# A change to a kernel

A Trainium2 kernel in raw Bass. Each change is traced through the code before it is run; then its result is given, and at the end why.

## The inputs

From the reference program:

~~~python
D_MODEL = 1024
BATCH = 1
SEQ = 512
DEPTH = 2
DEC_BATCH = 8
DEC_SEQ = 8
PAST_LEN = 4096
PAGE_SIZE = 128
D_PLE = 256
D_FF = 2816
D_HALF = D_MODEL // 2
H_A = 4
DK_A = D_HALF // H_A
DV_A = D_HALF // H_A
H_B = 4
DK_B = D_HALF // 2 // H_B
DV_B = D_HALF // H_B
GLA_RANK = 16
GLA_GATE_NORM = 16.0
H_C = 4
DK_C = D_MODEL // H_C
DV_C = 2 * D_MODEL // H_C
ROPE_THETA = 10000.0
CHUNK = 64
EPS = 1e-6
N_AB_LAYERS = (DEPTH + 1) // 2
N_RET_LAYERS = DEPTH // 2
AB_SIZES = (H_A * DK_A, H_A * DK_A, H_A * DV_A, H_A * DV_A,
            H_B * DK_B, H_B * DK_B, H_B * DV_B, GLA_RANK, H_B * DV_B)
RET_SIZES = (H_C * DK_C, H_C * DK_C, H_C * DV_C, H_C * DV_C)
kernel_name = "hgrn2_gla_retnet_macaron_step"
F32 = jnp.float32
_drawn_inputs = setup_inputs
def setup_inputs(seed: int = 0) -> dict:
    key = jax.random.key(seed)
    ks = iter(jax.random.split(key, 40))
    def nrm(shape, scale):
        return jax.random.normal(next(ks), shape, F32) * scale
    def gain(shape):
        return 1.0 + nrm(shape, 0.02)
    d_ab_in = sum(AB_SIZES)
    d_ret_in = sum(RET_SIZES)
    return {
        "x_prompt": nrm((BATCH, SEQ, D_MODEL), 1.0),
        "x_sample": nrm((DEC_BATCH, DEC_SEQ, D_MODEL), 1.0),
        "state_hgrn": nrm((N_AB_LAYERS, DEC_BATCH, H_A, DK_A, DV_A), 0.5),
        "state_gla": nrm((N_AB_LAYERS, DEC_BATCH, H_B, DK_B, DV_B), 0.5),
        "state_ret": nrm((N_RET_LAYERS, DEC_BATCH, H_C, DK_C, DV_C), 0.5),
        "p_prompt": nrm((DEPTH, BATCH, SEQ, D_PLE), 1.0),
        "p_sample": nrm((DEPTH, DEC_BATCH, DEC_SEQ, D_PLE), 1.0),
        "norm_ffn1": gain((DEPTH, D_MODEL)),
        "ffn1_w_in": nrm((DEPTH, D_MODEL, 2 * D_FF), D_MODEL ** -0.5),
        "ffn1_w_out": nrm((DEPTH, D_FF, D_MODEL), D_FF ** -0.5),
        "norm_mix": gain((DEPTH, D_MODEL)),
        "ab_w_in": nrm((N_AB_LAYERS, D_MODEL, d_ab_in), D_MODEL ** -0.5),
        "ab_w_gk2": nrm((N_AB_LAYERS, GLA_RANK, H_B * DK_B), GLA_RANK ** -0.5),
        "ab_b_gk": nrm((N_AB_LAYERS, H_B * DK_B), 0.1),
        "hgrn_lb_logits": nrm((N_AB_LAYERS + 1, H_A * DK_A), 0.5),
        "ab_gn_hgrn": gain((N_AB_LAYERS, DV_A)),
        "ab_gn_gla": gain((N_AB_LAYERS, DV_B)),
        "ab_w_out": nrm((N_AB_LAYERS, H_A * DV_A + H_B * DV_B, D_MODEL), D_MODEL ** -0.5),
        "ret_w_in": nrm((N_RET_LAYERS, D_MODEL, d_ret_in), D_MODEL ** -0.5),
        "ret_gn": gain((N_RET_LAYERS, DV_C)),
        "ret_w_out": nrm((N_RET_LAYERS, H_C * DV_C, D_MODEL), (H_C * DV_C) ** -0.5),
        "norm_ffn2": gain((DEPTH, D_MODEL)),
        "ffn2_w_in": nrm((DEPTH, D_MODEL, 2 * D_FF), D_MODEL ** -0.5),
        "ffn2_w_out": nrm((DEPTH, D_FF, D_MODEL), D_FF ** -0.5),
        "norm_ple": gain((DEPTH, D_MODEL)),
        "ple_w_gate": nrm((DEPTH, D_MODEL, D_MODEL), D_MODEL ** -0.5),
        "ple_w_proj": nrm((DEPTH, D_PLE, D_MODEL), D_PLE ** -0.5),
        "norm_final": gain((D_MODEL,)),
    }
def setup_inputs(seed=0):
    import zlib
    import numpy as np
    out = dict(_drawn_inputs(seed))
    spreads = {}
    factors = {'norm_ffn1': 3.616,
     'ab_gn_hgrn': 20.274,
     'ab_gn_gla': 20.114,
     'ret_gn': 61.032,
     'norm_ffn2': 5.853,
     'norm_ple': 64.0,
     'norm_final': 9.657}
    for name, (base, spread) in spreads.items():
        noise = np.random.default_rng([zlib.crc32(name.encode()), seed]).standard_normal(out[name].shape)
        drawn = base * np.exp(spread * noise) if base else spread * noise
        out[name] = __import__('jax').numpy.asarray(drawn.astype(out[name].dtype))
    for name, factor in factors.items():
        out[name] = (out[name] * factor).astype(out[name].dtype)
    return out
~~~

## The kernel

This version passes the check below. Parts that the changes do not touch are left out, as marked.

~~~python
import numpy as np
import concourse.bass as bass
import concourse.mybir as mybir
F32 = mybir.dt.float32
F32R = mybir.dt.float32r
I32 = mybir.dt.int32
ALU = mybir.AluOpType
ACT = mybir.ActivationFunctionType
P = 128
D = 1024
NB = D // P
TP, TS = 512, 64
T = TP + TS
TH = T // 2
NBAT, LS = 8, 8
# ... lines 16 to 49 left out
def closes(w):
    return w is not None and w.kind == "in" and (w.j % PART == PART - 1 or w.j == NTILE - 1)
# ... lines 52 to 81 left out
class Lin:
    def __init__(self, c, k=0, i=None, start=0):
        if i is None or isinstance(i, int):
# ... lines 85 to 98 left out
FROM_ONE = ("taken0", "taken1", "o_done", "oss", "orms", "ot", "omixl", "kl", "turned_out",
            "hid_low", "rkv", "rmix", "rnew", "ratt", "rturned_out")
def count(name, n):
    n = n if isinstance(n, Lin) else Lin(n)
    assert n.lowest() >= 0 and (not n.k or n.lowest() > 0 or name in FROM_ONE), name
    return (n + 1 if name in FROM_ONE else n).value()
def two(ap):
    return ap.rearrange("p (a b) -> p a b", a=2)
def build(nc, d, out):
    at = [16512]
    def sb(name, cols, dt=F32, where=None):
        n = int(np.prod(cols)) * 4
        if where is None:
# ... lines 112 to 114 left out
    ps = nc.alloc_psum_tensor("ps", [P, 8, 512], F32)
# ... lines 116 to 191 left out
    gU = sb("gU", [T])
# ... lines 193 to 199 left out
    decay = sb("decay", [2, T])
# ... lines 201 to 204 left out
    S0 = sb("S0", [NBAT, P])
    Sn = sb("Sn", [NBAT, P])
    vm = sb("vm", [2, NBAT, P])
# ... lines 208 to 256 left out
    def S(name):
        if name not in sems:
            sems[name] = nc.alloc_semaphore(name)
        return sems[name]
# ... lines 261 to 308 left out
    def pairs_at(units, c):
        w = units[c - 2] if 2 <= c < len(units) + 2 else None
        if w is None:
# ... lines 312 to 325 left out
    def tail_at(units, c):
        w = units[c - 2] if 2 <= c < len(units) + 2 else None
        if w is None or w.kind != "in" or w.j <= 3 * PART:
# ... lines 329 to 335 left out
    def per_group(name, ns):
        return {"sig": 4 if ns == 1 else 2, "scores": 8 * ns, "picked": 8 * ns, "qu": 8, "kl": 7, "u_up": 7,
                "l_up": 8, "turned": 2 * ns + 4, "turned_out": 2 * ns + 4, "s_step": 3, "S0_in": 16, "S_out": 32,
                "s_new": 1, "orr": 4}.get(name, ns)
# ... lines 340 to 351 left out
    def group_count(name, ns, i, pair, k):
        if ns == 1:
            return Lin(k, per_group(name, 1), i, 1)
        assert name not in ("k_ready", "q_ready")
        return Lin(H * per_group(name, 1) + pair * per_group(name, 2) + k)
    @block.sync
    def _(sp):
# ... lines 359 to 375 left out
        def unit_pieces(w, before):
            if before is None:
# ... lines 378 to 411 left out
    def _(pe):
# ... lines 413 to 423 left out
        def unit(n, u, rhs, K, w0=0, before=None, between=None, ks=None):
# ... lines 425 to 428 left out
            if before is None and between is None:
                product(s, w0, rhs, K, slot).then_inc(S("unit"), 1)
                return
            for k in ks or range(K):
                if before is not None:
# ... lines 434 to 443 left out
                if between is not None and k % 2 == 1:
                    between(k // 2)
# ... lines 446 to 455 left out
        def gated_group(ns, n, u, i, pair, previous_norm, following=True):
            G = lambda name, k: group_count(name, ns, i, pair, k)
            rows = [slice(0, P)] if ns == 1 else [slice(0, 64), slice(64, P)]
            def scores(lev):
# ... lines 460 to 474 left out
                if ns == 2 and lev <= 3:
                    if lev:
                        pe.wait_ge(S("picked"), count("picked", G("picked", 2 * lev)))
                    else:
                        pe.wait_ge(S("turned_out"), count("turned_out", G("turned_out", 0)))
                    sample(0).then_inc(S("first_sample"), 1)
                    pe.wait_ge(S("first_sample"), count("first_sample", 4 * pair + lev + 1))
                    sample(1)
                for s in range(ns):
                    j = lev * ns + s
                    bank = 4 + j % 2
                    if j >= 2:
                        pe.wait_ge(S("picked"), count("picked", G("picked", j - 1)))
# ... lines 488 to 494 left out
                    if ns == 1 and lev <= 3:
                        if j:
                            pe.wait_ge(S("picked"), count("picked", G("picked", j)))
# ... lines 498 to 500 left out
            def free_turn():
                reached = early(pe, count("turned_out", G("turned_out", turn[0])))
                pe.wait_ge(S("ones"), 1)
                pe.wait_ge(S("turned_out"), reached)
                turn[0] += 1
            def turn_tiles(src, prompt):
# ... lines 507 to 512 left out
                last.then_inc(S("turned"), 1)
# ... lines 514 to 518 left out
                if prompt:
                    pe.wait_ge(S("kl"), count("kl", G("kl", 7)))
                turn_tiles(kl[:, 0, :], prompt)
            def state_prompt():
                free_turn()
                for s in range(ns):
                    for c in range(CH):
                        last = nc.tensor.matmul(ps[rows[s], 7, c * P:(c + 1) * P], lhsT=klt[:, c, rows[s]],
                                                rhs=vt[:, s, c, :], start=True, stop=True)
                last.then_inc(S("turned"), 1)
            def state_sample():
                free_turn()
                pe.wait_ge(S("picked"), count("picked", G("picked", 8 * ns)))
                for s in range(ns):
                    pe.wait_ge(S("vm"), count("vm", G("vm", s + 1)))
                    for a in range(2):
                        last = nc.tensor.matmul(ps[rows[s], 6 + a, :], lhsT=klt[0:TS, CH, rows[s]],
                                                rhs=vm[0:TS, s, 4 * a:4 * a + 4, :], start=True, stop=True)
                last.then_inc(S("turned"), 1)
            def outputs(s):
                if s:
                    pe.wait_ge(S("orms"), count("orms", G("orms", s)))
                else:
                    pe.wait_ge(S("qu"), count("qu", G("qu", 8)))
                    pe.wait_ge(S("S0_in"), count("S0_in", G("S0_in", 16)))
                for c in range(CH):
                    t = slice(c * P, (c + 1) * P)
                    last = nc.tensor.matmul(ps[:, 4, t], lhsT=vt[:, s, c, :], rhs=att[:, s, t],
                                            start=True, stop=(c == 0))
                    if c:
                        last = nc.tensor.matmul(ps[:, 4, t], lhsT=St[rows[s], c - 1, :], rhs=qu[rows[s], 0, t],
                                                start=False, stop=True)
                last = nc.tensor.matmul(ps[:, 5, 0:TS], lhsT=vt[0:TS, s, CH, :], rhs=att[0:TS, s, TP:T],
                                        start=True, stop=True, skip_group_check=True)
                if s:
                    last.then_inc(S("own_tokens"), 1)
                    pe.wait_ge(S("own_tokens"), count("own_tokens", pair + 1))
                for b in range(NBAT):
                    t = slice(LS * b, LS * b + LS)
                    last = nc.tensor.matmul(ps[:, 5, t], lhsT=S0[rows[s], b, :],
                                            rhs=qu[rows[s], 0, TP + LS * b:TP + LS * b + LS],
                                            start=False, stop=True, skip_group_check=True)
                last.then_inc(S("o_done"), 1)
            v = lambda s, prompt: (lambda: turn_v(s, u + s, prompt))
            if ns == 1:
                between = {
                    (0, 0): [previous_norm], (0, 2): [lambda: scores(0)], (0, 3): [lambda: scores(1)],
                    (1, 0): [v(0, True), lambda: scores(2)], (1, 1): [v(0, False), lambda: scores(3)],
                    (1, 2): [lambda: scores(4)], (1, 3): [lambda: scores(5)],
                    (2, 0): [lambda: scores(6)], (2, 1): [lambda: scores(7)],
                    (2, 2): [lambda: turn_kl(True)], (2, 3): [lambda: turn_kl(False)],
                    (3, 0): [state_prompt], (3, 1): [state_sample], (3, 2): [lambda: outputs(0)],
                }
            else:
                between = {
                    (0, 0): [previous_norm], (0, 1): [lambda: scores(0)], (0, 3): [lambda: scores(1)],
                    (1, 0): [v(0, True)], (1, 1): [v(0, False)], (1, 2): [lambda: scores(2)],
                    (2, 0): [v(1, True)], (2, 1): [v(1, False)], (2, 2): [lambda: scores(3)],
                    (3, 0): [lambda: scores(4)], (3, 2): [lambda: scores(5)],
                    (4, 0): [lambda: scores(6)], (4, 1): [lambda: scores(7)],
                    (4, 2): [lambda: turn_kl(True)], (4, 3): [lambda: turn_kl(False)],
                    (5, 0): [state_prompt], (5, 1): [state_sample, lambda: outputs(0)],
                    (5, 2): [lambda: head_norm(ns, i, pair, 0)], (5, 3): [lambda: outputs(1)],
                }
            def put_in(k):
                def run(q):
# ... lines 585 to 590 stand in the diff
                for k in range(2 * ns, 2 * ns + 2):
                    unit(n + k, u + k, hin, NB, ks=range(NB - 2), between=put_in(k), before=mixed)
                    put_in(k)(3)
                head_norm(ns, i, pair, 1)
                for block in (NB - 2, NB - 1):
                    for k in range(2 * ns, 2 * ns + 2):
                        unit(n + k, u + k, hin, NB, ks=[block], before=mixed)
        def mixed(k):
            pe.wait_ge(S("omixl"), count("omixl", k + 1))
        def head_norm(ns, i, pair, s):
            pe.wait_ge(S("osq"), count("osq", group_count("osq", ns, i, pair, s + 1)))
            for a in range(2):
                last = nc.tensor.matmul(ps[:, 4 + a, 0:TH], lhsT=ones[:, :],
                                        rhs=hsq[max(s, 0)][:, a * TH:(a + 1) * TH], start=True, stop=True)
            last.then_inc(S("oss"), 1)
        def retention_head(n, u, i, before_last=False, last_head=False):
            R = lambda k, per: Lin(k, per, i)
            def turn_k(kk):
                pe.wait_ge(S("rturned_out"), count("rturned_out", R(kk, 6)))
                if kk == 0:
                    pe.wait_ge(S("rot_k0"), count("rot_k0", R(1, 1)))
                    pe.wait_ge(S("rot_k1"), count("rot_k1", R(1, 1)))
# ... lines 613 to 651 left out
            def old_states(r):
# ... lines 653 to 663 left out
                for kk in range(2):
                    for j in range(4):
                        b = BATCHES[4 * r + j]
                        last = nc.tensor.matmul(ps[32 * j:32 * j + 32, 7, :], lhsT=qd[:, kk, LS * b:LS * b + 32],
# ... lines 668 to 716 left out
            between = {
# ... lines 718 to 732 left out
            def put_in(k):
                def run(q):
                    for step in between.get((k, q), ()):
                        step()
                return run
            for k in range(8 if last_head else 12):
                unit(n + k, u + k, xin, NB, between=put_in(k))
            if last_head:
                projection(n + 8, u + 8, between={
# ... lines 742 to 746 left out
        def projection(n, u, ready=None, between={}):
            for m in range(NB):
                wait = lambda k: pe.wait_ge(S("rmixl"), count("rmixl", ready(k)))
                if m == 0 and ready is None:
                    pe.wait_ge(S("rmixl"), count("rmixl", 4 * (H - 1)))
                unit(n + m // 2, u + m, hin, 4, w0=4 * (m % 2), before=wait if m == 0 and ready else None)
                for step in between.get(m, ()):
                    step()
        def pair_product(w, q, free, reached, ready=None):
# ... lines 756 to 758 left out
            for k in range(w.pairs):
                if ready is not None:
# ... lines 761 to 768 left out
        def blocks_ready(w, units, t):
            f = w.v // N_UNITS
            if w is units[0]:
# ... lines 772 to 783 left out
        def first_unit(norm, n, u, quarter=2):
            def between(q):
                if q == quarter:
                    norm_sum(norm)
            unit(n, u, xin, NB, before=lambda k: pe.wait_ge(S("xl_made"), count("xl_made", NB * norm + k + 1)),
                 between=between)
        pe.wait_ge(S("ones"), count("ones", 1))
        for ph_ in phases:
# ... lines 792 to 820 left out
            elif ph_["kind"] == "ab":
# ... lines 822 to 841 left out
                gated_group(2, n, u, None, 1, lambda: head_norm(2, None, 0, 1), following=False)
# ... lines 843 to 863 left out
    def _(act):
# ... lines 865 to 887 left out
        def gated_group(ns, n, u, i, pair, previous, following):
            G = lambda name, k: group_count(name, ns, i, pair, k)
            rounds = [0]
            def turn_out(dst, prompt):
                rounds[0] += 1
                act.wait_ge(S("turned"), count("turned", G("turned", rounds[0])))
                if prompt:
                    src = ps[:, 7, :].rearrange("p (c k) -> p c k", c=CH)
                    nc.scalar.activation(dst[:, 0:CH, :], src, ACT.Copy).then_inc(S("turned_out"), 1)
                else:
                    nc.scalar.activation(dst[0:TS, CH, :], ps[0:TS, 7, 0:P], ACT.Copy).then_inc(S("turned_out"), 1)
# ... lines 899 to 940 left out
            if following:
                step(2 * ns)
            turn_out(klt, False)
            if following == "hgrn":
# ... lines 945 to 948 left out
            if ns == 2:
                head_root(ns, i, pair, 0)
                output(1)
            if following:
                step(2 * ns + 1)
            if following == "hgrn":
# ... lines 955 to 967 left out
        def decay_exp(p):
            act.wait_ge(S("gk_min"), count("gk_min", p + 1))
            nc.scalar.activation(decay[:, p, :], gkz[p], ACT.Exp, scale=1.0 / 16).then_inc(S("decay"), 1)
# ... lines 971 to 975 left out
        def ffn(norm, n, u, j0, units):
# ... lines 977 to 1015 left out
            def high(w, q):
# ... lines 1017 to 1020 left out
                if w is units[0] and q == 2:
# ... lines 1022 to 1143 left out
        def head_root(ns, i, pair, s):
            G = lambda name, k: group_count(name, ns, i, pair, k)
# ... lines 1146 to 1148 left out
        def heads_high(ns, i, pair, s, heads=None):
            G = lambda name, k: group_count(name, ns, i, pair, k)
            for r in heads or range(ns):
                q = s - ns + 1 + r
                act.wait_ge(S("omix"), count("omix", G("omix", q + 1)))
                dst = hid[0][:, i + q, :] if ns == 1 else hid[0][:, 4 + 2 * pair + q, :]
# ... lines 1155 to 1314 left out
    def _(dve):
# ... lines 1316 to 1327 left out
        def add_to_x(m, u, scale):
            dve.wait_ge(S("unit"), count("unit", u + 1))
            nc.vector.scalar_tensor_tensor(out=two(x[:, m, :]), in0=pair_of(u), scalar=scale, in1=two(x[:, m, :]),
                                           op0=ALU.mult, op1=ALU.add).then_inc(S(f"taken{u.mod(2)}"), 1)
# ... lines 1332 to 1341 left out
        def gated_group(ns, n, u, i, pair, previous, following):
            G = lambda name, k: group_count(name, ns, i, pair, k)
            U = gU[:, :] if ns == 1 else decay[:, pair, :]
            def picked(lev):
                for s in range(ns):
# ... lines 1347 to 1351 left out
                    if lev == 0:
# ... lines 1353 to 1356 left out
                        m = ident[:, :].unsqueeze(1).broadcast_to([P, CH, P])
                        nc.vector.tensor_tensor(dst, src, m, ALU.mult)
                        nc.vector.tensor_tensor(att[0:TS, s, TP:T], smp, ident[0:TS, 0:TS], ALU.mult)\
                            .then_inc(S("picked"), 1)
                        continue
                    dve.wait_ge(S("picked"), count("picked", G("picked", j)))
# ... lines 1363 to 1366 left out
                    m = masks[:, lev - 1, :].rearrange("p (b h) -> p b h", h=h).unsqueeze(1).broadcast_to([P, CH, b, h])
# ... lines 1368 to 1373 left out
                    last.then_inc(S("picked"), 1)
            def level(lev):
# ... lines 1376 to 1384 left out
                nc.vector.tensor_tensor(qu[:, lev % 2, 0:R // 2].rearrange("p (b h) -> p b h", h=h),
                                        left_right(gq[:, 0:R], h)[1], left_right(U[:, 0:R], h)[1], ALU.mult)\
# ... lines 1387 to 1389 left out
                v = U[:, 0:R].rearrange("p (b a h) -> p b a h", a=2, h=h)
                nc.vector.tensor_tensor(v[:, :, 1, :], v[:, :, 1, :],
                                        v[:, :, 0, h - 1:h].broadcast_to([P, R // (2 * h), h]), ALU.mult)\
# ... lines 1393 to 1405 left out
            picked(0)
# ... lines 1407 to 1409 left out
            picked(1)
# ... lines 1411 to 1415 left out
            picked(2)
            invert(2)
            level(4)
            if ns == 2:
                dve.wait_ge(S("turned"), count("turned", G("turned", 2)))
# ... lines 1421 to 1423 left out
                picked(3)
# ... lines 1425 to 1429 left out
                picked(4)
# ... lines 1431 to 1433 left out
                picked(5)
                level(7)
                gated(1)
            else:
                picked(3)
# ... lines 1439 to 1444 left out
                picked(4)
# ... lines 1446 to 1448 left out
                picked(5)
                level(7)
                gated(0)
            picked(6)
            dve.wait_ge(S("scores"), count("scores", G("scores", 7 * ns)))
            dve.wait_ge(S("u_up"), count("u_up", G("u_up", 7)))
            nc.vector.tensor_tensor(qu[:, 0, :], gq[:, :], U, ALU.mult).then_inc(S("qu"), 1)
            picked(7)
            if following:
                split(n + (2 * ns + 2))
                if following == "hgrn":
                    scaled(kz[:, :], u + 2 * ns)
                else:
                    dve.wait_ge(S("kl"), count("kl", G("kl", 7)))
                    scaled(gk[:, :], u + 2 * ns)
            k = 2 * ns + 3
            dve.wait_ge(S("turned"), count("turned", G("turned", k)))
            for c in range(CH):
                src = ps[:, 7, c * P:(c + 1) * P]
                if c == 0:
                    nc.vector.tensor_copy(St[:, 0, :], src).then_inc(S("s_step"), 1)
                    continue
                dve.wait_ge(S("s_step"), count("s_step", G("s_step", c)))
                last = nc.vector.scalar_tensor_tensor(out=St[:, c, :], in0=St[:, c - 1, :],
# ... lines 1473 to 1486 stand in the diff
                split(n + (2 * ns + 3))
                if following == "hgrn":
                    scaled(qz[:, :], u + 2 * ns + 1)
                    queries_ready(i, 1)
                else:
                    dve.wait_ge(S("unit"), count("unit", u + (2 * ns + 2)))
# ... lines 1493 to 1498 stand in the diff
                past(dve, "head_gated", HEAD // 2 * f + k // 2)
                dve.wait_ge(S("unit"), count("unit", u + (k + 1)))
                nc.vector.tensor_tensor(dst[:, :, :], pair_of(u + k), two(rinv[:, :]), ALU.mult)\
                    .then_inc(S(f"taken{(u + k).mod(2)}"), 1)
            def head_gated(t):
                k = u + (2 * t + 1)
                dve.wait_ge(S("head_silu"), HEAD // 2 * f + t + 1)
                past(dve, "hb_low", 45 * f)
                dve.wait_ge(S(f"taken{k.mod(2)}"), count(f"taken{k.mod(2)}", k.div(2) + 1))
                nc.vector.tensor_tensor(hb[:, t // 2, 2 * (t % 2):2 * (t % 2) + 2, :], fa[:, :, :], fb[:, :, :], ALU.mult)\
                    .then_inc(S("head_gated"), 1)
            def x_normed(k):
                past(dve, "xt_low", 2 * KP * f + 2 * k - 2)
                for b in range(2):
                    nc.vector.scalar_tensor_tensor(out=xs[:, k % 2, 2 * b:2 * b + 2, :], in0=two(x[:, 2 * k + b, :]),
                                                   scalar=gains[:, norm, 2 * k + b:2 * k + b + 1], in1=two(rinv[:, :]),
                                                   op0=ALU.mult, op1=ALU.mult).then_inc(S("xn"), 1)
            def x_low(k, sums):
                b, s = (slice(3, 7), slice(4, 8)) if sums else (slice(0, 3), slice(1, 4))
                dve.wait_ge(S("xt_lift"), 2 * KP * f + count_x.index((k, sums)) + 1)
                nc.vector.tensor_tensor(xt[1][:, k, b, :], ps[:, 4:4 + s.stop - s.start, 0:TH], xt[0][:, k, b, :],
# ... lines 1520 to 1522 left out
            def low(w, q):
# ... lines 1524 to 1528 left out
                if w is units[0] and q in (1, 5, 6):
# ... lines 1530 to 1538 left out
            def add_half(w, q, m, a):
# ... lines 1540 to 1543 left out
                nc.vector.scalar_tensor_tensor(out=x_, in0=bank(w, q), scalar=0.5, in1=x_,
                                               op0=ALU.mult, op1=ALU.add).then_inc(S(f"out{q}"), 1)
            def first_sum(w):
# ... lines 1547 to 1552 left out
                nc.vector.tensor_tensor(fa[:, 1, :], bank(w, 2), snap_a[:, :], ALU.add).then_inc(S("out2"), 1)
            def second_sum(w):
# ... lines 1555 to 1560 left out
                nc.vector.tensor_tensor(c22[:, :], bank(w, 7), snap_z[:, :], ALU.add).then_inc(S("out7"), 1)
# ... lines 1562 to 1570 left out
            def third_sum(w):
# ... lines 1572 to 1577 left out
                nc.vector.tensor_tensor(fa[:, 0, :], bank(w, 3), snap_u[:, w.v % 2, :], ALU.add).then_inc(S("out3"), 1)
            def fa_free(w):
                if w is units[0]:
# ... lines 1581 to 1583 left out
            def hb_free(w):
                pair = w.j // 2 - 2
                if pair >= 0:
                    dve.wait_ge(S("hb_low"), 5 * (9 * f + pair) + 5)
# ... lines 1588 to 1756 left out
        def keys_ready(i, ahead):
            h = i + ahead
            dve.wait_ge(S("sig"), count("sig", group_count("sig", 1, i, None, 4 * ahead + 2)))
            nc.vector.tensor_scalar(gU[:, :], s1[:, :], one_lb_at(h), lb_at(h), ALU.mult, ALU.add)
            nc.vector.tensor_scalar(gk[:, :], s2[:, :], one_lb_at(h), None, ALU.mult).then_inc(S("k_ready"), 1)
        def queries_ready(i, ahead):
            dve.wait_ge(S("sig"), count("sig", group_count("sig", 1, i, None, 4 * ahead + 3)))
            nc.vector.tensor_tensor(gq[:, :], gq[:, :], qz[:, :], ALU.mult).then_inc(S("q_ready"), 1)
        def root_inverse(ns, i, pair, s, quarter):
# ... lines 1766 to 1769 left out
            dve.wait_ge(S("orms"), count("orms", group_count("orms", ns, i, pair, q + 1)))
            nc.vector.reciprocal(hsq[r][:, o:o + w], hsq[r][:, o:o + w]).then_inc(S("orr"), 1)
        def heads_output(ns, i, pair, s, heads=None):
            G = lambda name, k: group_count(name, ns, i, pair, k)
# ... lines 1774 to 1807 left out
        def retention_head(n, u, i, before_last=False, last_head=False):
            R = lambda k, per: Lin(k, per, i)
            def picked(j):
# ... lines 1811 to 1818 left out
            def new_states(q, kk):
                dve.wait_ge(S("rkv"), count("rkv", R(2 * q + kk + 1, 8)))
                for a in range(2):
                    st = state(2 * q + a, last_head)[:, kk, :]
                    nc.vector.scalar_tensor_tensor(out=st, in0=st, scalar=gam, in1=ps[:, 6 + a, :],
                                                   op0=ALU.mult, op1=ALU.add).then_inc(S("rnew"), 1)
            for k in range(4):
                picked(k)
# ... lines 1827 to 1833 left out
            for gb in range(4):
                for q, kk in ((), ((0, 0), (0, 1), (1, 0)), ((1, 1),), ((2, 0), (2, 1)))[gb]:
                    new_states(q, kk)
                if gb == 0:
                    picked(4)
# ... lines 1839 to 1844 left out
            def centred():
                dve.wait_ge(S("rmean"), count("rmean", R(1, 1)))
                for vb in range(4):
                    nc.vector.scalar_tensor_tensor(out=two(ro[:, vb, :]), in0=ps[:, 4:6, 0:TH], scalar=-1.0 / 512,
                                                   in1=two(ro[:, vb, :]), op0=ALU.mult, op1=ALU.add)\
# ... lines 1850 to 1888 left out
            turned = lambda: rotate(u + 8, lambda k, per: R(k + per, per), rv, rk, "rot_k0", 2, 3)
            if before_last:
                turned()
                return
            for m in range(NB):
                if m == 2:
                    turned()
# ... lines 1896 to 1905 left out
        nc.vector.tensor_tensor(lbs, lbe[:, 0:4], lbe[:, 4:8], ALU.add).then_inc(S("lb"), 1)
# ... lines 1907 to 1911 left out
        nc.vector.tensor_scalar(one_lb, lb, -1.0, 1.0, ALU.mult, ALU.add).then_inc(S("lb"), 1)
# ... lines 1913 to 1915 left out
        for m in range(NB):
# ... lines 1917 to 1919 left out
            if m == 1:
                nc.vector.tensor_tensor(sqsum[:, :], sq[:, 0, :], sq[:, 1, :], ALU.add).then_inc(S("sqsum"), 1)
            elif m:
                dve.wait_ge(S("sqsum"), count("sqsum", m - 1))
                nc.vector.tensor_tensor(sqsum[:, :], sqsum[:, :], sq[:, m % 2, :], ALU.add)\
                    .then_inc(S("sqsum"), 1)
        for ph_ in phases:
# ... lines 1927 to 1939 left out
            elif ph_["kind"] == "ab":
# ... lines 1941 to 1946 left out
                split(n + 3)
                scaled(kz[:, :], u + 1)
                dve.wait_ge(S("gkz"), count("gkz", 1))
                for p in range(2):
                    nc.vector.tensor_scalar(two(gkz[p]), ps[:, 4 + 2 * p:6 + 2 * p, 0:TH], bgk[:, p:p + 1], None,
                                            ALU.add).then_inc(S("gkz_out"), 1)
                keys_ready(0, 0)
                split(n + 4)
                scaled(qz[:, :], u + 2)
                queries_ready(0, 0)
                n, u = n + 3, u + 3
                gated_group(1, n, u, 0, None, None, "hgrn")
                with dve.Fori(1, H - 1) as i:
                    gated_group(1, Lin(n.c, 4, i, 1), Lin(u.c, 4, i, 1), i, None,
                                (1, i, None, -1), "hgrn")
                gated_group(1, n + 4 * (H - 1), u + 4 * (H - 1), H - 1, None,
                            (1, H - 2, None, 0), "gla")
                n, u = n + 4 * H, u + 4 * H
                gated_group(2, n, u, None, 0, (1, H - 1, None, 0), "gla")
                n, u = n + N_GLA, u + N_GLA
                gated_group(2, n, u, None, 1, (2, None, 0, 1), None)
                for r in range(2):
# ... lines 1969 to 1974 stand in the diff
                    split(n + (m + 2))
                    if m:
                        norm_low(norm + 1, m - 1)
                norm_low(norm + 1, NB - 1)
            elif ph_["kind"] == "ret":
                dve.wait_ge(S("rope_in"), count("rope_in", 32))
                queries_keys(n, u, lambda k, per: Lin(k))
                rotate(u, lambda k, per: Lin(k), rv, rk, "rot_k0", 2, 3)
                with dve.Fori(0, H - 2) as i:
                    retention_head(Lin(n.c + 4, N_RET, i), Lin(u.c + 4, 12 + NB, i), i)
                retention_head(n + (4 + (H - 2) * N_RET), u + (4 + (H - 2) * (12 + NB)), H - 2, before_last=True)
                n, u = n + (H - 1) * N_RET, u + (4 + (H - 1) * (12 + NB) - NB)
                retention_head(n, u, H - 1, last_head=True)
                for m in range(NB):
                    add_to_x(m, u + (8 + NB + m), 1.0)
                    if m % 2 == 1 and m < NB - 1:
                        split(n + (14 + m // 2))
                    if m:
                        norm_low(norm + 1, m - 1)
                norm_low(norm + 1, NB - 1)
                split(n + (13 + NB // 2))
            else:
# ... lines 1997 to 2008 left out
                for m in range(NB):
# ... lines 2010 to 2015 left out
                    nc.vector.tensor_tensor(x[:, m, :], x[:, m, :], pt[:, m % 2, :], ALU.add).then_inc(S("p_added"), 1)
# ... lines 2017 to 2028 left out
    def _(pool):
        def norm_total(norm):
            for m in range(1, NB):
                pool.wait_ge(S("sq"), count("sq", NB * norm + m + 1))
                if m == 1:
                    if norm:
                        pool.wait_ge(S("norm_sum"), count("norm_sum", norm))
                    nc.gpsimd.tensor_tensor(sqsum[:, :], sq[:, 0, :], sq[:, 1, :], ALU.add).then_inc(S("sqsum"), 1)
                else:
                    pool.wait_ge(S("sqsum"), count("sqsum", 7 * norm + m - 1))
                    nc.gpsimd.tensor_tensor(sqsum[:, :], sqsum[:, :], sq[:, m % 2, :], ALU.add)\
                        .then_inc(S("sqsum"), 1)
        def gated_group(ns, u, i, pair, previous):
            G = lambda name, k: group_count(name, ns, i, pair, k)
            U = gU[:, :] if ns == 1 else decay[:, pair, :]
            reached = early(pool, count("turned_out", G("turned_out", 0)))
            pool.wait_ge(S("ones"), 1)
            pool.wait_ge(S("turned_out"), reached)
            pool.wait_ge(S("o_done"), count("o_done", G("o_done", 0)))
            if ns == 1:
                pool.dma_start(S0[:, :, :], d["s_hgrn"][i]).then_inc(S("S0_in"), 16)
            else:
                pool.dma_start(S0[:, :, :], d["s_gla"][pair]).then_inc(S("S0_in"), 16)
# ... lines 2052 to 2056 left out
            if ns == 2:
                pool.wait_ge(S("decay"), count("decay", 2))
            for lev in range(1, NLEV + 1):
# ... lines 2060 to 2062 left out
                if lev > 1:
                    if lev > 3:
                        pool.wait_ge(S("scores"), count("scores", G("scores", (lev - 1) * ns)))
                    elif lev == 2:
                        pool.wait_ge(S("turned_out"), count("turned_out", G("turned_out", 0)))
                    pool.wait_ge(S("kl_pad"), 1)
                    nc.gpsimd.tensor_tensor(left_right(kl[:, lev % 2, 0:R], h)[0], left_right(gk[:, 0:R], h)[0],
                                            left_right(gL[:, 0:R], h)[0], ALU.mult).then_inc(S("kl"), 1)
                    pool.wait_ge(S("kl"), count("kl", G("kl", lev - 1)))
                    pool.wait_ge(S("u_up"), count("u_up", G("u_up", lev - 1)))
                lv = gL[:, 0:R].rearrange("p (b a h) -> p b a h", a=2, h=h)
                uv = U[:, 0:R].rearrange("p (b a h) -> p b a h", a=2, h=h)
                nc.gpsimd.tensor_tensor(lv[:, :, 0, :], lv[:, :, 0, :],
                                        uv[:, :, 1, h - 1:h].broadcast_to([P, R // (2 * h), h]), ALU.mult)\
                    .then_inc(S("l_up"), 1)
                if lev == 6 and previous:
                    heads_low(*previous)
                if lev == 4:
                    for s in range(ns):
                        pool.wait_ge(S("turned_out"), count("turned_out", G("turned_out", 2 * s + 2)))
                        nc.gpsimd.tensor_tensor(
                            vm[0:TS, s, :, :], vt[0:TS, s, CH, :].unsqueeze(1).broadcast_to([TS, NBAT, P]),
                            batch_of[0:TS, :].unsqueeze(2).broadcast_to([TS, NBAT, P]), ALU.mult)\
                            .then_inc(S("vm"), 1)
            pool.wait_ge(S("l_up"), count("l_up", G("l_up", 8)))
            pool.wait_ge(S("scores"), count("scores", G("scores", 7 * ns)))
            nc.gpsimd.tensor_tensor(kl[:, 0, :], gk[:, :], gL[:, :], ALU.mult).then_inc(S("kl"), 1)
            reached = early(pool, count("turned_out", G("turned_out", 2 * ns + 3)))
            pool.wait_ge(S("ones"), 1)
# ... lines 2092 to 2097 stand in the diff
            dst = out["hgrn_s"][i] if ns == 1 else out["gla_s"][pair]
            pool.dma_start(dst, Sn[:, :, :]).then_inc(S("S_out"), 16)
        def heads_low(ns, i, pair, s):
            G = lambda name, k: group_count(name, ns, i, pair, k)
            for r in range(ns):
                q = s - ns + 1 + r
                pool.wait_ge(S("omixh"), count("omixh", G("omixh", q + 1)))
                if ns == 1:
                    hi, lo = hid[0][:, i + q, :], hid[1][:, i + q, :]
# ... lines 2107 to 2113 stand in the diff
                dst = [xs[:, k % 2, 4 + b, :] for b in range(4)]
                done = 4 * (KP * f + k)
                pool.wait_ge(S("xn"), 2 * KP * f + 2 * k + 2)
                nc.gpsimd.tensor_tensor(dst[0], src[0], src[1], ALU.subtract).then_inc(S("xt_sum"), 1)
                pool.wait_ge(S("xt_sum"), done + 1)
                nc.gpsimd.tensor_tensor(dst[1], src[2], dst[0], ALU.subtract).then_inc(S("xt_sum"), 1)
                nc.gpsimd.tensor_tensor(dst[2], src[2], src[0], ALU.subtract).then_inc(S("xt_sum"), 1)
                pool.wait_ge(S("xt_sum"), done + 2)
                nc.gpsimd.tensor_tensor(dst[3], src[3], dst[1], ALU.subtract).then_inc(S("xt_sum"), 1)
            def high(w, q):
                c = slice(0, w.pairs * P)
                if q == 4:
                    half_landed(pool, w, "2")
                    src = half(w.n + 1, 1)
                else:
                    pool.wait_ge(S("sum"), reached(SUM_ORDER, w, {7: 3, 5: 1, 6: 2, 3: 4}[q]))
                    src = half(w.n + 1, 0) if q == 7 else wsum[:, {5: 0, 6: 1, 3: 2}[q], :]
                if w.v:
                    product_done(pool, before(w), q)
                if w is units[0] and q in (7, 3, 4):
                    pool.wait_ge(S("unit"), u + (HEAD - 1 if q == 7 else HEAD))
                nc.gpsimd.tensor_copy(slot(w, q, 0)[:, c], src[:, c]).then_inc(S("pool_high"), 1)
            def weight_sum(w, s):
                c = slice(0, w.pairs * P)
                a11, a12, a21, a22 = half(w.n, 0), half(w.n, 1), half(w.n + 1, 0), half(w.n + 1, 1)
                if s == 1:
# ... lines 2140 to 2142 left out
                    out_, in0, in1, op = wsum[:, 0, :], a21, a22, ALU.add
# ... lines 2144 to 2186 left out
        def rotate(u, R, src, dst, k, a, done):
# ... lines 2188 to 2194 left out
            nc.gpsimd.tensor_tensor(dst[:, 1, :], dst[:, 1, :], rtp[:, :], ALU.add).then_inc(S(done), 1)
        def retention_head(u, i, before_last=False, last_head=False):
            R = lambda k, per: Lin(k, per, i)
            def second_states():
# ... lines 2199 to 2201 left out
                for b in range(4, NBAT):
# ... lines 2203 to 2205 left out
                    pool.dma_start(state(b, last_head), d["s_ret"][Lin(BATCHES[b], NBAT, i).value()]).then_inc(S("rS1_in"), 16)
# ... lines 2207 to 2211 left out
            nc.gpsimd.tensor_tensor(qd[:, :, 0:TS], rq[:, :, TP:T], qdec.unsqueeze(1).broadcast_to([P, 2, TS]), ALU.mult)\
# ... lines 2213 to 2217 left out
            nc.gpsimd.tensor_tensor(kdm[0:TS, :, :], kd[0:TS, CH, :].unsqueeze(1).broadcast_to([TS, 4, 2 * P]),
                                    row_of[0:TS, :].unsqueeze(2).broadcast_to([TS, 4, 2 * P]), ALU.mult)\
# ... lines 2220 to 2222 left out
            def next_states(b):
# ... lines 2224 to 2226 left out
                pool.dma_start(rS0[:, b, :, :], d["s_ret"][Lin(BATCHES[b] + NBAT, NBAT, i).value()])\
# ... lines 2228 to 2233 left out
            for q in range(4):
# ... lines 2235 to 2237 left out
                for b in (2 * q, 2 * q + 1):
                    pool.dma_start(out["ret_s"][Lin(BATCHES[b], NBAT, i).value()], state(b, last_head))\
# ... lines 2240 to 2250 left out
                pool.wait_ge(S("rmixh"), count("rmixh", R(vb + 1, 4)))
                nc.gpsimd.tensor_tensor(hid[1][:, vb, :], ro[:, vb, :], hid[0][:, vb, :], ALU.subtract)\
                    .then_inc(S("rmixl"), 1)
            if not last_head:
                rotate(u + 8, lambda k, per: R(k + per, per), rv, rk, 3, 2, "rot_k1")
            pool.wait_ge(S("rSt_stored"), count("rSt_stored", R(16, 16)))
        nc.gpsimd.memset(ones[:, :], 1.0).then_inc(S("ones"), 1)
        for ph_ in phases:
            norm = ph_["norm"]
            if ph_["kind"] == "ffn":
                ffn(ph_["j"] // TAIL, ph_["u"], ph_["units"])
            elif ph_["kind"] == "ab":
                pool.wait_ge(S("hid_low"), count("hid_low", ph_["j"]))
                pool.wait_ge(S("norm_sum"), count("norm_sum", norm + 1))
                pool.dma_start(masks[:, :, :], d["masks"]).then_inc(S("masks_in"), 16)
                nc.gpsimd.memset(kl[:, :, :], 0.0).then_inc(S("kl_pad"), 1)
                pool.dma_start(gk2, d["gk2"]).then_inc(S("gk2_in"), 16)
                pool.wait_ge(S("small_in"), count("small_in", 32))
                u0 = ph_["u"]
                gated_group(1, Lin(u0 + 3), 0, None, None)
                with pool.Fori(1, H) as i:
# ... lines 2272 to 2278 stand in the diff
                pool.dma_start(sinT[:, :], d["sinT"]).then_inc(S("rope_in"), 16)
                for b in range(4):
                    pool.dma_start(rS0[:, b, :, :], d["s_ret"][BATCHES[b]]).then_inc(S(f"rS0_in{b}"), 16)
                pool.dma_start(sel[:, :], d["sel"]).then_inc(S("sel_in"), 16)
                nc.gpsimd.memset(qd[:, :, TS:TS + 32], 0.0).then_inc(S("qd_pad"), 1)
                pool.wait_ge(S("rope_in"), count("rope_in", 32))
                load_tables(0)
                u0 = Lin(ph_["u"])
                rotate(u0, lambda k, per: Lin(k), rz, rq, 1, 1, "rot_q1")
                rotate(u0, lambda k, per: Lin(k), rv, rk, 3, 2, "rot_k1")
                with pool.Fori(0, H - 2) as i:
                    retention_head(Lin(ph_["u"] + 4, 12 + NB, i), i)
                retention_head(u0 + (4 + (H - 2) * (12 + NB)), H - 2, before_last=True)
                retention_head(u0 + (4 + (H - 1) * (12 + NB) - NB), H - 1, last_head=True)
                for b in range(4):
                    pool.wait_ge(S(f"rS0_in{b}"), count(f"rS0_in{b}", 16 * H))
                    pool.wait_ge(S(f"rS_out{b}"), count(f"rS_out{b}", 16 * H))
                pool.wait_ge(S("rS1_in"), count("rS1_in", 64 * H))
                pool.wait_ge(S("rS1_out"), count("rS1_out", 64 * H))
            else:
                pool.wait_ge(S("hid_low"), count("hid_low", ph_["j"]))
# ... lines 2300 to 2304 left out
def _weight_stream(a):
# ... lines 2306 to 2314 left out
    def pair(w, k0, pairs, c1, c2):
# ... lines 2316 to 2320 left out
    def ffn(w_in, w_out):
# ... lines 2322 to 2324 left out
        for u in ffn_units(0, 0):
            if u.kind == "in":
                pair(w_in, 0, KP, u.j * P, DFF + u.j * P)
            else:
                pair(w_out, PART * u.part, PART // 2, 2 * u.m * P, (2 * u.m + 1) * P)
# ... lines 2330 to 2371 left out
def _constants():
# ... lines 2373 to 2380 left out
    pos = np.concatenate([np.arange(TP), PAST + np.tile(np.arange(LS), NBAT)]).astype(np.float32)
    ang = (inv[:, None] * pos[None, :]).astype(np.float32).astype(np.float64)
    ctab = np.zeros((H, P, CT), np.float32)
    for h in range(H):
# ... lines 2385 to 2388 left out
        ctab[h, 0:TS, TP:TP + TS] = np.where((s // LS == t // LS) & (t >= s), np.exp(lg * (t - s)) / 16, 0)
        ctab[h, :, TP + TS:TP + 2 * TS] = np.exp(lg * (np.arange(TS) % LS + 1))[None, :]
# ... lines 2391 to 2393 left out
        ctab[h, 0:TS, o + CH] = np.exp(lg * (LS - 1 - np.arange(TS) % LS)) / 16
        ctab[h, :, o + CH + 1] = np.exp(lg * LS)
    sel = np.zeros((P, 2 * TS + 4), np.float32)
    for j, b in enumerate(BATCHES):
        for t in range(LS):
            sel[32 * (j % 4) + t, j // 4 * TS + LS * b + t] = 1
    sel[0:TS, 2 * TS:] = np.arange(TS)[:, None] % 32 // LS == np.arange(4)[None, :]
    return {"masks": masks, "sel": sel, "cosT": np.cos(ang).astype(np.float32), "sinT": np.sin(ang).astype(np.float32),
            "ctab": ctab, "ident": np.eye(P, dtype=np.float32)}
def kernel(**inputs):
# ... lines 2404 to 2418 left out
    small[0:TS, 16:24] = np.arange(TS)[:, None] // LS == np.arange(NBAT)[None, :]
    s_ret = a["state_ret"][0].transpose(1, 0, 2, 3).reshape(H * NBAT, 2, P, 4 * P).transpose(0, 2, 1, 3)
    s_gla = a["state_gla"][0].reshape(NBAT, 2, 2, 64, P).transpose(1, 2, 3, 0, 4).reshape(2, P, NBAT, P)
# ... lines 2422 to 2432 left out
    shapes = {"yT": (NB, P, T), "hgrn_p": (H, P, P), "gla_p": (2, P, P), "ret_p": (H, P, 2, 4 * P),
              "hgrn_s": (H, P, NBAT, P), "gla_s": (2, P, NBAT, P), "ret_s": (H * NBAT, P, 2, 4 * P)}
# ... lines 2435 to 2440 left out
    return (c(y[:TP]).reshape(1, TP, D), c(y[TP:]).reshape(NBAT, LS, D),
            r["hgrn_p"].reshape(1, 1, H, P, P), r["gla_p"].reshape(1, 1, H, 64, P),
            c(r["ret_p"].transpose(0, 2, 1, 3)).reshape(1, 1, H, 2 * P, 4 * P),
            c(r["hgrn_s"].transpose(2, 0, 1, 3)).reshape(1, NBAT, H, P, P),
            c(r["gla_s"].reshape(2, 2, 64, NBAT, P).transpose(3, 0, 1, 2, 4)).reshape(1, NBAT, H, 64, P),
            c(r["ret_s"].reshape(H, NBAT, P, 2, 4 * P).transpose(1, 0, 3, 2, 4)).reshape(1, NBAT, H, 2 * P, 4 * P))
~~~

## The check

Each version is built for the chip and then run in the instruction-level simulator with its race detector on. The run must end, and the outputs must be finite and agree with the reference within bounds. A version can fail by a data race, a semaphore race, a deadlock, NaN or inf, wrong values, a read of memory that it has not written, or a refusal by the build. The simulator fills memory that was never written with NaN and refuses most reads of bytes that still belong to an earlier tile.

## Change 1, to the kernel above

~~~diff
--- before.py
+++ after.py
@@ -585,6 +585,8 @@
                     for step in between.get((k, q), ()):
                         step()
                 return run
+            if not following:
+                between[5, 1], between[5, 3] = between[5, 1][1:], between[5, 3] + [state_sample]
             for k in range(2 * ns + (2 if following else 0)):
                 unit(n + k, u + k, xin, NB, between=put_in(k))
             if not following:
@@ -1473,14 +1475,9 @@
                                                       scalar=U[:, c * P + P - 1:c * P + P], in1=src,
                                                       op0=ALU.mult, op1=ALU.add)
                 last.then_inc(S("turned_out" if c == CH - 1 else "s_step"), 1)
-            dve.wait_ge(S("S0_in"), count("S0_in", G("S0_in", 16)))
-            Tb = U[:, TP:T].rearrange("p (b t) -> p b t", t=LS)[:, :, LS - 1:LS].broadcast_to([P, NBAT, P])
-            nc.vector.tensor_tensor(Sn[:, :, :], S0[:, :, :], Tb, ALU.mult).then_inc(S("s_new"), 1)
-            dve.wait_ge(S("s_new"), count("s_new", G("s_new", 1)))
-            dve.wait_ge(S("turned"), count("turned", G("turned", k + 1)))
-            nc.vector.tensor_tensor(Sn[:, :, :].rearrange("p (a b) k -> p a (b k)", a=2),
-                                    Sn[:, :, :].rearrange("p (a b) k -> p a (b k)", a=2), ps[:, 6:8, :], ALU.add)\
-                .then_inc(S("turned_out"), 1)
+            if not following:
+                return
+            sample_states(ns, i, pair)
             if following == "hgrn":
                 keys_ready(i, 1)
             if following:
@@ -1493,6 +1490,18 @@
                     nc.vector.scalar_tensor_tensor(out=two(gq[:, :]), in0=pair_of(u + (2 * ns + 1)), scalar=0.125,
                                                    in1=two(rinv[:, :]), op0=ALU.mult, op1=ALU.mult)\
                         .then_inc(S(f"taken{(u + (2 * ns + 1)).mod(2)}"), 1)
+        def sample_states(ns, i, pair):
+            G = lambda name, k: group_count(name, ns, i, pair, k)
+            U = gU[:, :] if ns == 1 else decay[:, pair, :]
+            k = 2 * ns + 3
+            dve.wait_ge(S("S0_in"), count("S0_in", G("S0_in", 16)))
+            Tb = U[:, TP:T].rearrange("p (b t) -> p b t", t=LS)[:, :, LS - 1:LS].broadcast_to([P, NBAT, P])
+            nc.vector.tensor_tensor(Sn[:, :, :], S0[:, :, :], Tb, ALU.mult).then_inc(S("s_new"), 1)
+            dve.wait_ge(S("s_new"), count("s_new", G("s_new", 1)))
+            dve.wait_ge(S("turned"), count("turned", G("turned", k + 1)))
+            nc.vector.tensor_tensor(Sn[:, :, :].rearrange("p (a b) k -> p a (b k)", a=2),
+                                    Sn[:, :, :].rearrange("p (a b) k -> p a (b k)", a=2), ps[:, 6:8, :], ALU.add)\
+                .then_inc(S("turned_out"), 1)
         def ffn(norm, n, u, j0, units):
             f = j0 // TAIL
             def head_scaled(dst, k):
@@ -1969,6 +1978,7 @@
                     root_inverse(2, None, 1, 1, 2 * r)
                     root_inverse(2, None, 1, 1, 2 * r + 1)
                     heads_output(2, None, 1, 1, heads=[r])
+                sample_states(2, None, 1)
                 n, u = n + 4, u + 4
                 for m in range(NB):
                     add_to_x(m, u + m, 1.0)
@@ -2092,6 +2102,8 @@
             pool.wait_ge(S("turned_out"), reached)
             dst = out["hgrn_p"][i] if ns == 1 else out["gla_p"][pair]
             pool.dma_start(dst, St[:, CH - 1, :]).then_inc(S("S_out"), 16)
+            if pair == 1:
+                heads_low(2, None, 1, 1)
             reached = early(pool, count("turned_out", G("turned_out", 2 * ns + 4)))
             pool.wait_ge(S("ones"), 1)
             pool.wait_ge(S("turned_out"), reached)
@@ -2107,7 +2119,8 @@
                 else:
                     hi, lo = hid[0][:, 4 + 2 * pair + q, :], hid[1][:, 4 + 2 * pair + q, :]
                 nc.gpsimd.tensor_tensor(lo, hout[r], hi, ALU.subtract).then_inc(S("omixl"), 1)
-            pool.wait_ge(S("S_out"), count("S_out", G("S_out", 32 * (s + 1) // ns)))
+            if pair is None:
+                pool.wait_ge(S("S_out"), count("S_out", G("S_out", 32 * (s + 1) // ns)))
         def ffn(f, u, units):
             def x_sums(k):
                 src = [xs[:, k % 2, b, :] for b in range(4)]
@@ -2272,7 +2285,7 @@
                     gated_group(1, Lin(u0 + 3, 4, i, 1), i, None, (1, i, None, -1))
                 gated_group(2, Lin(u0 + 3 + 4 * H), None, 0, (1, H - 1, None, 0))
                 gated_group(2, Lin(u0 + 3 + 4 * H + N_GLA), None, 1, (2, None, 0, 1))
-                heads_low(2, None, 1, 1)
+                pool.wait_ge(S("S_out"), count("S_out", group_count("S_out", 2, None, 1, 32)))
             elif ph_["kind"] == "ret":
                 pool.wait_ge(S("hid_low"), count("hid_low", ph_["j"]))
                 pool.dma_start(cosT[:, :], d["cosT"]).then_inc(S("rope_in"), 16)
~~~

### Trace

1. Hunks in order.
- PE `gated_group`, `not following`: `between[5, 1]` loses its first entry (`state_sample`) and `between[5, 3]` gains it last. Touches banks 4 to 7, `turned`, `o_done`.
- DVE `gated_group`: the `Sn` block becomes `sample_states`, with a `return` before it when `not following`. Touches `Sn`, `S0`, `decay`, banks 6 and 7, `s_new`, `turned_out`.
- DVE gets the definition of `sample_states`.
- DVE `ab` phase: `sample_states(2, None, 1)` after the `heads_output` loop.
- Pool `gated_group`: `heads_low(2, None, 1, 1)` between the `St` store and the wait for the last `turned_out`, for pair 1.
- Pool `heads_low`: the `S_out` wait remains only for `pair is None`.
- Pool `ab` phase: `heads_low` at the end is replaced by a wait for the full `S_out` count.

2. PE dictionary. Before, `(5, 1)` held `[state_sample, lambda: outputs(0)]`. After, `between[5, 1][1:]` is `[outputs(0)]`, and `(5, 3)` is `[outputs(1), state_sample]`. Only the pair 1 call passes `following=False`. Its unit `k = 5` runs `ks=range(NB - 2)`, blocks 0 to 5, so `between` fires for q = 0, 1, 2 and `put_in(5)(3)` fires by hand. Every entry still runs once.

3. Turn count. The turns are v0 twice, v1 twice, kl twice, `state_prompt`, `state_sample`: 8, which is `2 * ns + 4`. `turn[0]` is 7 at `state_sample` before and after, because `outputs` does not touch it. That numbering is sound.

4. Which waits left the front of `outputs(0)`? `state_sample` performed `free_turn()` with `turned_out` at G(7), `picked` at G(8 * ns) = G(16), and `vm` up to G(2). The remaining waits in `outputs(0)` are `qu` at G(8) and `S0_in` at G(16). The body of `outputs` is printed whole, with no other wait for s = 0.

5. Does `outputs(0)` need `turned_out` G(7)? It reads `lhsT=St[rows[s], c - 1, :]` for c = 1, 2, 3, which are `St` blocks 0, 1, 2. DVE writes these after `dve.wait_ge(S("turned"), ...G("turned", k))` with k = 7. The `turned` number 7 comes from `state_prompt`, which PE issues at `(5, 0)`. Block 0 is a `tensor_copy` incrementing `s_step`, the next ones follow, and block 3 increments `turned_out` to G(7). PE formerly met that value before `outputs(0)`.

6. Does something else on PE close it? From `state_prompt` at `(5, 0)` to `outputs(0)` at `(5, 1)`, PE runs blocks 2 and 3 of unit 5 with `mixed(2)` and `mixed(3)`, that is `omixl` 3 and 4. Those are HGRN heads, made by Pool long before. `qu` G(8) is incremented by DVE before `picked(7)`, and so before the `turned` 7 wait and all `St` writes. `S0_in` is a load of `S0`. No printed PE wait reads `s_step` here. Could the omitted lines 425 to 428 of `unit` hold a slot wait that helps? They are executed at the start of unit 5, before `state_prompt` is issued, so they cannot stand for DVE work that depends on `state_prompt`. Omitted lines 434 to 443 sit inside the k loop and are not visible. A weight wait there would concern splits. In the `not following` path DVE has no printed split between `picked(7)` and the `St` writes.

7. Consequence. The matmuls of `outputs(0)` with `St[rows[0], 0..2, :]` and the DVE writes of `St[:, 0..2, :]` have no ordering. The engines have their own instruction streams and meet only through semaphores, as the Trainium skill's architecture overview states. This is a missing read-after-write edge. PE can also reach the read after only two blocks of matmul, while DVE must do a copy and two dependent steps, so stale `St` of pair 0 is likely read.

8. `picked` G(16). `outputs(0)` reads `att[:, 0, t]`, which `picked(7)` still updates. It also writes bank 4, where score j = 14 lies (`bank = 4 + j % 2`). `picked(7)` is issued after the `qu` increment and reads banks 4 and 5. With G(16) gone, only indirect paths remain. `state_prompt` waits for `turned_out` G(6) from ACT, whose `turn_out(klt, False)` waits for `turned`. The `kl` chain needs `scores` G(14), not `picked` G(16). ACT lines 899 to 940 are left out, so a hidden cover is not excluded, but the printed lines give none. The Trainium skill's PSUM page says that two engines on one bank and quadrant at once is a `PSUM_COLLISION`, so this is a second hazard of the same class.

9. `heads_low` without its wait. During pair 1, `lev == 6` runs `heads_low(2, None, 0, 1)`, which formerly waited for `S_out` with 32 * 2 / 2 = 32 of pair 0. That held Pool until the stores of `St[:, CH - 1, :]` and `Sn` for pair 0 had read their bytes. It came before Pool's `kl` 7, which leads to `turned` 7 and then DVE's new `St`. With `pair is None` false, the wait is gone. DVE's pair 1 write of `St[:, 3, :]` is then not ordered against the pair 0 DMA read by any printed line. Omitted Pool lines 2052 to 2056 might hold something. As printed, it is another write-after-read gap.

10. `sample_states` on DVE. It waits for `turned` G(8), made by `state_sample` at `(5, 3)`. PE there needs `turned_out` G(7), which DVE gives before its `return`. `root_inverse` needs `orms` from ACT, which needs `head_norm(1)`, issued after `state_sample`. No cycle is formed. The last `turned_out` increment follows G(7) on the same DVE queue. Names `U` and `k` are redefined inside, so no name is missing.

11. Pool order. `heads_low(2, None, 1, 1)` waits for `omixh`, whose inputs come from `heads_output` on DVE, placed before `sample_states`. Pool then waits for `turned_out` G(8). PE's blocks 6 and 7 need `omixl` 7 and 8, which this call makes without needing G(8). No deadlock shows. The final wait is for the full `S_out` total, which can be met only with both stores of each pair landed.

12. Weighing. Nothing printed points to a build refusal, and the new waits form no cycle. The lost `turned_out` G(7) edge in front of `outputs(0)` is there on every schedule and would be reported at the `St` access, unless the dropped `S_out` edge or the `picked` edge is reported sooner. All three are the same class. Wrong values could follow from stale `St`, but the race detector should speak first. The forecast is a data race.

Verdict before the run: it fails with a data race (chance of passing: 4 in 100).

### Result

The version failed with a data race.

~~~text
RaceCondition: Single-core race (core 0)
READ(att_104) without proper synchronization with prior op WRITE(att_104) which is DVE instruction #875, but this READ is only synchronized with DVE instructions through #874.
Prior Instruction I-30266 : DVE CopyPredicated wait:S[picked]>=62 out=[dt.float32@att_104_set+64:[[1152, 128], [128, 4], [1, 64]]] in=[dt.int32@masks_110_set+384:[[448, 128], [0, 4], [1, 64]], dt.float32@ps_set+2048:[[4096, 128], [1, 256]]]  update:S[picked]++1
Current Instruction I-6897 :  PE Matmult wait:S[S0_in]>=96 out=[dt.float32@ps_set+2048:[[4096, 128], [1, 128]]] in=[dt.float32@att_104_set:[[1152, 128], [1, 128]], dt.float32@vt_103_set:[[1280, 128], [1, 128]]] start_tensor_calc=True stop_tensor_calc=True tile_size=(128, 128) tile_position=(0, 0) 
  F
~~~

## Trying a fix

Step 8 found it: the matmul of `outputs(0)` reads `att` and writes bank 4 (`ps_set+2048`) while DVE #875, waiting `picked` 62 = 32 + 16 + 14, is `j` 14. The repair must supply `picked` G(16), and mend steps 5 and 9 too: `turned_out` G(7) and pair 0's `S_out`.

~~~diff
--- before.py
+++ after.py
@@ -542,4 +542,7 @@
                     pe.wait_ge(S("qu"), count("qu", G("qu", 8)))
                     pe.wait_ge(S("S0_in"), count("S0_in", G("S0_in", 16)))
+                    if pair == 1:
+                        pe.wait_ge(S("picked"), count("picked", G("picked", 8 * ns)))
+                        pe.wait_ge(S("turned_out"), count("turned_out", G("turned_out", 2 * ns + 3)))
                 for c in range(CH):
                     t = slice(c * P, (c + 1) * P)
@@ -2120,5 +2123,5 @@
                     hi, lo = hid[0][:, 4 + 2 * pair + q, :], hid[1][:, 4 + 2 * pair + q, :]
                 nc.gpsimd.tensor_tensor(lo, hout[r], hi, ALU.subtract).then_inc(S("omixl"), 1)
-            if pair is None:
+            if pair != 1:
                 pool.wait_ge(S("S_out"), count("S_out", G("S_out", 32 * (s + 1) // ns)))
         def ffn(f, u, units):
~~~

`picked` G(16) covers `att` and banks 4 and 5, `turned_out` G(7) covers `St`, and `S_out` again holds Pool before `kl` 7. All three are reached without `state_sample` or pair 1's `Sn` store, so no cycle forms. The eighth `turned_out` follows the wait for seven. The risk left is a buffer of the delayed `state_sample` or `sample_states` that shares bytes with a later one in left-out lines. A pass is more likely than not. Chance of passing: 72 in 100.

The patched version passed the check.

The run confirms that the three waits together pass the check; the patched version was not run on a chip. The patch cures the fault, and the move of `state_sample` behind `outputs(1)` stays. The waits in `outputs(0)` only restore an order that stood before the change, since the overlap that they remove was the fault. None of the three waits was tested alone, so the run does not prove that each is needed. On the DVE queue the increment that makes `turned_out` G(7) comes after `picked(7)`, so that wait may cover `picked` G(16) as well.

## Why change 1 failed

Engines synchronise only through semaphores, so a wait protects whatever follows it on its queue. Before the change, `state_sample` ran first at `(5, 1)`, and its own waits, with those of `free_turn`, also covered `outputs(0)`, which itself waits only for `qu` and `S0_in`. The move to `(5, 3)` put those waits behind `outputs(0)`, so its first matmul reads `att` with no wait for the DVE instructions of `picked(7)`.

A chip is exposed too (not run). That matmul could use unfinished `att`, and it could write bank 4 while DVE reads bank 4, which the skill's PSUM page describes as a collision.

The trace in hindsight. The forecast was right. Step 4 decided it by listing the waits that left with `state_sample`; step 8 reached the reported `picked` edge. Step 12 put the `St` edge first while leaving room for `picked`; the c = 0 matmul reads `att` before any `St` read at c = 1, and the message confirms that order. Step 6 rested on left-out lines of `unit`, step 8 on left-out ACT lines, step 9 on left-out Pool lines. The first result settles step 8's doubt: no hidden line covers `picked`. It bears out step 6 too: PE was synchronised with DVE only through #874, the `St` writes come later on the DVE queue, and `outputs` has no wait between its c = 0 matmul and its first read of `St`. It does not settle step 9, and the pass does not either, since the patched version closes all three gaps at once: `outputs(0)` waits for `picked` G(16) and `turned_out` G(7), and `if pair != 1:` restores pair 0's store wait.

To carry over. When a step is moved later on one engine's queue, list every wait inside it and check which following instructions relied on those waits, for every buffer that they read or write (here `att`, `St` and the PSUM banks 4 and 5).
